# A change to a kernel

A Trainium2 kernel in raw Bass. Each change is traced through the code before it is run; then its result is given, and at the end why.

## The inputs

From the reference program:

~~~python
D_MODEL = 1024
BATCH = 1
SEQ = 256
DEPTH = 1
GLA_HEADS = 4
GLA_DK = 64
GLA_DV = 128
GLA_RANK = 16
GLA_TAU = 16.0
GLA_CHUNK = 64
MOBA_HEADS = 8
MOBA_HD = 64
MOBA_BLOCK = 256
MOBA_TOPK = 3
MOBA_QCHUNK = 64
ROPE_THETA = 10000.0
MIX_WIDTH = GLA_HEADS * GLA_DV + MOBA_HEADS * MOBA_HD
IN_SPLITS = (GLA_HEADS * GLA_DK, GLA_HEADS * GLA_DK, GLA_HEADS * GLA_DV, GLA_HEADS * GLA_DV,
             GLA_RANK, MOBA_HEADS * MOBA_HD, MOBA_HEADS * MOBA_HD, MOBA_HEADS * MOBA_HD)
IN_WIDTH = sum(IN_SPLITS)
PEER_HEADS = 8
PEER_NKEYS = 128
PEER_N = PEER_NKEYS * PEER_NKEYS
PEER_QDIM = 256
PEER_TOPK = 16
PEER_TOKCHUNK = 128
EPS = 1e-6
DEPTH_2 = 2
PLE_DIM = 256
BLOCK = 128
SB_HEADS = 8
SB_DIM = 64
SB_WIDTH = SB_HEADS * SB_DIM
HG_HEADS = 4
HG_DK = 128
HG_DV = 128
HG_QK = HG_HEADS * HG_DK
HG_V = HG_HEADS * HG_DV
HG_CHUNK = 64
AB_SPLITS = [SB_WIDTH] * 3 + [HG_QK] * 2 + [HG_V] * 2
AB_IN = sum(AB_SPLITS)
AB_OUT = SB_WIDTH + HG_V
SW_HEADS = 16
SW_KV_HEADS = 4
def setup_inputs(seed=0):
    out = dict(first_inputs(seed))
    for name, value in second_inputs(seed + 1).items():
        if name != "x":
            out[name + "_2"] = value
    return out
def setup_inputs(seed=0):
    import zlib
    import numpy as np
    out = dict(_drawn_inputs(seed))
    spreads = {}
    factors = {'gla_b_alpha': 2.838,
     'gla_out_norm_w': 4.944,
     'moba_q_norm_w': 8.0,
     'moba_k_norm_w': 8.0,
     'mix_scale': 5.554,
     'norm2_w': 25.589,
     'mix_norm_2': 3.925,
     'hg_out_norm_2': 7.07,
     'q_norm_2': 8.0,
     'k_norm_2': 8.0,
     'sinks_2': 64.0,
     'ffn_norm_2': 3.456,
     'ffn_conv_b_2': 3.612,
     'ple_norm_2': 64.0,
     'rel_bias_2': 4.992}
    for name, (base, spread) in spreads.items():
        noise = np.random.default_rng([zlib.crc32(name.encode()), seed]).standard_normal(out[name].shape)
        drawn = base * np.exp(spread * noise) if base else spread * noise
        out[name] = __import__('jax').numpy.asarray(drawn.astype(out[name].dtype))
    for name, factor in factors.items():
        out[name] = (out[name] * factor).astype(out[name].dtype)
    return out
~~~

## The kernel

This version passes the check below. Parts that the changes do not touch are left out, as marked.

~~~python
from contextlib import ExitStack
import numpy as np
import concourse.bass as bass
from concourse import mybir
F32 = mybir.dt.float32
F32R = mybir.dt.float32r
U32 = mybir.dt.uint32
ALU = mybir.AluOpType
ACT = mybir.ActivationFunctionType
AX = mybir.AxisListType.X
P = 128
D = 1024
S = 256
TT = S // P
KC = D // P
# ... lines 16 to 23 left out
FT = DFF // P
LEVELS = [1, 2, 4, 8, 16, 32]
BANK = 512
PLAN = [("vecs", 1), ("norm0_0", 2), ("norm0_1", 2), ("win", 2), ("gr", 1), ("conv", 1), ("relb", 1),
# ... lines 28 to 35 left out
        ("mix1", 4), ("about", 3), ("norm3_0", 2), ("about_last", 1), ("norm3_1", 2), ("up0", FT),
# ... lines 37 to 40 left out
        ("sw_P2", 2), ("sw_O1", 1), ("sw_O2", 1), ("sw_P3", 4), ("mix2", 2), ("sw_O3", 1), ("mix2b", 2)]
SW_UNITS = 4
PLAN += [("cout", 3), ("norm6_0", 2), ("cout_last", 1), ("norm6_1", 2), ("up1", FT),
         ("down1_0", 2), ("norm7_0", 2), ("down1_1", 2), ("pT1", 1), ("gate1_first", 1), ("norm7_1", 2), ("gate1_mid", 1),
         ("proj1_0", 2), ("gate1", 2), ("proj1_1", 2)]
J, N = {}, {}
_at = 0
for _name, _n in PLAN:
    J[_name], N[_name] = _at, _n
    _at += _n
END = {k: J[k] + N[k] for k in J}
def tile_job(name, n, t):
# ... lines 53 to 56 left out
    if name in ("wout", "about", "cout"):
# ... lines 58 to 69 left out
def shape_constants():
# ... lines 71 to 77 left out
    put("ident", np.eye(P))
# ... lines 79 to 87 left out
    pos = np.arange(S, dtype=np.float32).reshape(TT, P)
# ... lines 89 to 109 left out
def build(nc, a, out, at):
    ctx = ExitStack()
    with ctx:
        sems = {}
        def sem(name):
            if name not in sems:
                sems[name] = ctx.enter_context(nc.semaphore(name))
            return sems[name]
        def sb(name, shape, dt=F32):
            return ctx.enter_context(nc.sbuf_tensor(name, shape, dt))
        SLOT, HALF = 4096, 2048
        O_RAW, O_HI, O_LO, O_SCR, O_XN, O_X, O_T, O_PROJ, O_A, O_B, O_END = np.cumsum(
            [0, 2 * SLOT, 2 * SLOT, 2 * SLOT, 4096, TT * D, TT * D, KC * S, 7168, 4096, 4096]).tolist()
        base = -(-nc.sbuf_base // 64) * 64
        sb("arena", [P, O_END])
        def place(name, shape, col, dt=F32):
            return nc.alloc_sbuf_tensor_at(name, shape, dt, offset=base + 4 * col)
        RAW = place("weights_raw", [P, 2 * SLOT], O_RAW)
        WHI = place("weights_hi", [P, 2 * SLOT], O_HI, F32R)
        WLO = place("weights_lo", [P, 2 * SLOT], O_LO, F32R)
        ROWS = place("expert_rows", [P, 6 * SLOT], O_RAW)
        SCR = place("scratch", [P, 4096], O_SCR)
        XN = place("x_norm", [P, TT, D], O_XN)
# ... lines 133 to 138 stand in the diff
        HHI = place("hidden_hi", [P, FT, S], O_PROJ, F32R)
        HLO = place("hidden_lo", [P, FT, S], O_SCR, F32R)
        PROJ_RAW = place("ple_proj_raw", [P, HALF], O_SCR + 2048)
        PROJ_HI = place("ple_proj_hi", [P, HALF], O_PROJ, F32R)
        PROJ_LO = place("ple_proj_lo", [P, HALF], O_PROJ + 2048, F32R)
        A = place("work_a", [P, 4096], O_A)
        B = place("work_b", [P, 4096], O_B)
        PHI = place("ple_hi", [P, 2, S], O_B + 1024, F32R)
        PLO = place("ple_lo", [P, 2, S], O_B + 1536, F32R)
        C = sb("consts", [P, sum(n for _, n in at.values())])
        VEC = sb("vec_cols", [P, 72])
# ... lines 150 to 154 left out
        PS = ctx.enter_context(nc.psum_tensor("ps", [P, 8, BANK], F32))
# ... lines 156 to 158 left out
        ident, cum, suf, incl, ones = (const(n) for n in ("ident", "cum", "suf", "incl", "ones"))
# ... lines 160 to 188 left out
        W_GR = SCR[:, 2048:2048 + KC * GRANK].rearrange("p (c n) -> p c n", c=KC)
        W_ALPHA = SCR[0:GRANK, 2176:2432]
        GRT = SCR[0:GRANK, 2432:2688]
        W_GR_HI, W_GR_LO = (place(f"w_gr_{x}", [P, KC * GRANK], O_SCR + 2688 + n * KC * GRANK, F32R)
                            for n, x in enumerate(("hi", "lo")))
# ... lines 194 to 236 left out
        XP = PS[:, XP_BANK:XP_BANK + 2, :]
# ... lines 238 to 250 left out
        SQT = XN[:, :, :].rearrange("p t d -> p (t d)").rearrange("p (v t) -> p v t", v=8)
# ... lines 252 to 261 left out
        pe_done, evac_done = sem("pe_done"), sem("evac_done")
# ... lines 263 to 277 left out
        RING = 4
        UP_BODIES = FT // RING
# ... lines 280 to 284 left out
        def ffn_and_ple(l):
            off = 3 * l
            down = [(f"down{l}", n, (off + FT + n) % RING, down_w[l, n * 2 * P:(n + 1) * 2 * P].rearrange("(c p) n -> p c n", p=P))
                    for n in range(FP)]
            up = [(f"up{l}", n, (off + n) % RING, None) for n in range(FT)]
            at = off + FT + FP
            gate = [x for n in range(2)
                    for x in chunk(f"gate{l}", n, [(at + 2 * n + h) % RING for h in range(2)], a["ple_gate_2"][l], 512 * n)]
            return up + down + gate + [(f"proj{l}", 0, RING, a["ple_proj_2"][l].rearrange("(c p) n -> p c n", p=P))]
        PIECES = [x for n, c in enumerate(WIN_ORDER) for x in chunk("win", n, ((2, 3), (0, 1))[n % 2], w_in, in_cols[c])]
        PIECES += [x for n in range(2) for x in chunk("wout", n, ((0, 1), (2, 3))[n], a["w_out"][0], 512 * n)]
        PIECES += [("query", n, n % RING, cols512(a["peer_w_query"][0], 256 * n, 256)) for n in range(8)]
        PIECES += [x for n, c in enumerate(AB_ORDER) for x in chunk("ab", n, ((0, 1), (2, 3))[n % 2], ab_in, 512 * c)]
        PIECES += [x for n in range(2) for x in chunk("about", n, ((0, 1), (2, 3))[n], a["ab_w_out_2"][0], 512 * n)]
        PIECES += ffn_and_ple(0)
        PIECES += [x for n in range(3) for x in chunk("c", n, ((1, 2), (3, 0))[n % 2], c_in, 512 * C_ORDER[n])]
        PIECES += [x for n in range(2) for x in chunk("cout", n, ((3, 0), (1, 2))[n], a["c_w_out_2"][0], 512 * n)]
# ... lines 302 to 305 left out
        for name, n, h, src in PIECES:
            w = Piece()
            w.h, w.src, w.before = h, src, holder[h]
            w.cols = slice(h * HALF, (h + 1) * HALF)
            w.raw, w.hi, w.lo = (PROJ_RAW, PROJ_HI, PROJ_LO) if h == RING else (t[:, w.cols] for t in (RAW, WHI, WLO))
            uses[h] += 1
            dmas[h] += 2 if name.startswith("up") else 1
            w.count, w.landed = uses[h], 16 * dmas[h]
            if name.startswith("down"):
                w.used = (sem("down_used"), (FP - 1) * int(name[-1]) + n + 1) if n < FP - 1 else (pe_done, END[name + "_1"])
            elif name.startswith("up"):
# ... lines 317 to 319 left out
            elif name.startswith("proj"):
                w.used = (pe_done, END[name + "_1"])
# ... lines 322 to 327 left out
        def split_hi(eng, copy, name, n):
# ... lines 329 to 332 left out
            copy(w.hi[:, :], w.raw[:, :]).then_inc(hi_ready[w.h], 1)
        def split_lo(eng, name, n):
            w = pieces[name, n]
            eng.wait_ge(raw_loaded[w.h], w.landed)
            eng.wait_ge(hi_ready[w.h], w.count)
            eng.tensor_tensor(w.lo[:, :], w.raw[:, :], w.hi[:, :].bitcast(F32), ALU.subtract).then_inc(lo_ready[w.h], 1)
# ... lines 339 to 345 left out
        def _(sp):
# ... lines 347 to 383 left out
            sp.wait_ge(evac_done, END["relb"])
            sp.dma_start(bias_scratch.rearrange("h (t u) -> h t u", u=PER),
                         BROW[:, 0:PER].unsqueeze(1).broadcast_to([SWH, P, PER])).then_inc(sem("bias_written"), 16)
            sp.wait_ge(pe_done, END["gla_A"])
# ... lines 388 to 391 left out
            sp.wait_ge(evac_done, END["mb_O1"])
# ... lines 393 to 403 left out
            for p in halves(0):
                load("about", p)
            sp.wait_ge(pe_done, END["hg_L5"])
            sp.wait_ge(sem("h_bexp"), 1)
            for p in halves(1):
                load("about", p)
            def ffn_loads(l):
                def load_up(h, col):
                    src = up_w[l].rearrange("(c p) (g n) -> p c g n", p=P, g=2)
                    dst = RAW[:, h * HALF:(h + 1) * HALF].rearrange("p (c g n) -> p c g n", c=KC, g=2)
                    for g in range(2):
                        sp.dma_start(dst[:, :, g, :], src[:, :, g, bass.ds(col, P)]).then_inc(raw_loaded[h], 16)
                def peeled(n):
                    free(f"up{l}", n)
                    load_up(pieces[f"up{l}", n].h, n * P)
                for n in range(RING):
                    peeled(n)
                with sp.Fori(1, UP_BODIES) as i:
                    for q in range(RING):
                        w = pieces[f"up{l}", q]
                        sp.wait_ge(hi_ready[w.h], i + (w.count - 1))
                        sp.wait_ge(lo_ready[w.h], i + (w.count - 1))
                        load_up(w.h, i * (RING * P) + q * P)
                for n in range(RING * UP_BODIES, FT):
# ... lines 428 to 443 left out
            sp.wait_ge(pe_done, END["proj0_1"])
            sp.dma_start(BIAS, bass.AP(bias_scratch.tensor, P - 1, [[PER - 1, P], [P * PER, SWH], [1, 2 * P]])
                         ).then_inc(sem("bias_loaded"), 16)
            for p in range(4):
                load("cout", p)
# ... lines 449 to 455 left out
        def _(pool):
            def split(name, n):
                w = pieces[name, n]
                pool.wait_ge(raw_loaded[w.h], w.landed)
                pool.wait_ge(hi_ready[w.h], w.count)
                for c0 in range(0, HALF, BANK):
                    c = slice(c0, c0 + BANK)
                    ins = pool.tensor_tensor(w.lo[:, c], w.raw[:, c], w.hi[:, c].bitcast(F32), ALU.subtract)
                ins.then_inc(lo_ready[w.h], 1)
# ... lines 465 to 477 left out
            pool.wait_ge(pe_done, END["gla_T"])
# ... lines 479 to 489 left out
            def values(u, q, b, first=False):
                if not first:
# ... lines 492 to 501 left out
            def unit(u, q, first=False, second=False):
                hold("idx_ready", u + 1)
                for b in range(4):
                    if first and b < 2:
# ... lines 506 to 517 left out
                    if b > 0:
                        values(u, q, b - 1, first)
                    elif not first:
                        values(u - 1, 1 - q, 3, second)
            unit(0, 0, first=True)
            unit(1, 1, second=True)
            with pool.Fori(1, UNITS // 2) as i:
                unit(i * 2, 0)
                unit(i * 2 + 1, 1)
            values(UNITS - 1, 1, 3)
            pool.wait_ge(sem("rows_summed"), 4 * UNITS)
            for p in (2, 3, 5, 7, 9, 11, 13):
                split("ab", p)
            pool.wait_ge(sem("h_sufexp"), 1)
            chunk_keys(hKST, hSF, 512, hKK)
# ... lines 533 to 539 stand in the diff
                        pool.wait_ge(sem("silu_done"), i * RING + (FT * l + q + 1))
                        g, u = CT[:, q, 0:S], CT[:, q, S:2 * S]
                        hi = HHI[:, :, :].rearrange("p c t -> p (c t)")[:, bass.ds(i * (RING * S) + q * S, S)]
                        lo = HLO[:, :, :].rearrange("p c t -> p (c t)")[:, bass.ds(i * (RING * S) + q * S, S)]
                        pool.tensor_tensor(hi, g, u, ALU.mult).then_inc(sem("hidden_hi_ready"), 1)
                        pool.tensor_tensor(g, g, u, ALU.mult).then_inc(sem("hidden_full"), 1)
                        pool.wait_ge(sem("hidden_full"), i * RING + (FT * l + q + 1))
                        pool.wait_ge(sem("hidden_hi_ready"), i * RING + (FT * l + q + 1))
                        pool.tensor_tensor(lo, g, hi.bitcast(F32), ALU.subtract).then_inc(sem("hidden_ready"), 1)
                with pool.Fori(0, UP_BODIES) as i:
                    hidden(i, RING)
                hidden(UP_BODIES, FT % RING)
# ... lines 552 to 555 left out
                if l == 0:
# ... lines 557 to 559 left out
                    for p in range(4):
                        split("cout", p)
        @block.scalar
        def _(act):
# ... lines 564 to 573 left out
            def x_hi(j, col=None, pairs=PAIRS, jobs=(0, 1, 2, 3)):
                for n in jobs:
                    m = pairs[n]
                    act.wait_ge(pe_done, j + n + 1)
                    if col is None:
                        ins = act.copy(XHI[:, 2 * m:2 * m + 2, :], PS[:, (j + n) % 8, :].rearrange("p (c t) -> p c t", c=2))
                    for c in range(0 if col is None else 2):
                        f = 2 * m + c
                        ins = nc.scalar.activation(XHI[:, f, :], PS[:, (j + n) % 8, c * S:(c + 1) * S], ACT.Copy,
# ... lines 583 to 587 left out
            def norm_root(k, t, first, second):
                xn = XN_PLE if k in (4, 7) else XN
                root_of = 2 * norm_no[t] + t + 1
                norm_no[t] += 1
                act.wait_ge(*first)
# ... lines 593 to 607 left out
                for m in range(2):
                    cols = slice(m * BANK, (m + 1) * BANK)
# ... lines 610 to 612 left out
            def norm_hi(k, t):
                for half in range(2):
                    j = J[f"norm{k}_{t}"] + half
                    act.wait_ge(pe_done, j + 1)
                    for c in range(4):
                        f = 4 * half + c
                        col = NORM_COL[k] + f
                        ins = nc.scalar.activation(XHI[:, f, t * P:(t + 1) * P], PS[:, j % 8, c * P:(c + 1) * P], ACT.Copy,
                                                   scale=VEC[:, col:col + 1])
                    ins.then_inc(sem("norm_hi_ready"), 1)
            def split(name, n):
                split_hi(act, act.copy, name, n)
# ... lines 625 to 638 left out
            act.copy(W_GR_HI[:, :], SCR[:, 2048:2048 + KC * GRANK]).then_inc(sem("gr_hi_ready"), 1)
# ... lines 640 to 651 left out
            act.wait_ge(evac_done, END["gla_cum"])
# ... lines 653 to 655 left out
            act.wait_ge(evac_done, END["gla_dec"])
# ... lines 657 to 674 left out
            def weights_out(j, t, u=None):
                for m in range(2 * (t + 1)):
# ... lines 677 to 679 left out
                    act.copy(dst, PS[:, (j + m) % 8, :].rearrange("p (b t) -> p b t", b=4)).then_inc(evac_done, 1)
# ... lines 681 to 699 left out
            def residual_norm(k, name, between):
                sqrt_table()
                norm_root(k, 0, *(added(tile_job(name, n, 0)) for n in range(2)))
                norm_hi(k, 0)
                for piece in between:
                    split(*piece)
                norm_root(k, 1, *(added(tile_job(name, n, 1)) for n in range(2)))
                norm_hi(k, 1)
            mixed(0, "wout")
            residual_norm(1, "wout", [("query", 0), ("query", 1)])
# ... lines 710 to 724 left out
            def diag(u, b, wait=True):
# ... lines 726 to 728 left out
                for k in range(4):
                    ins = nc.scalar.activation(DIAG[:, b % 2, k, :], ident, ACT.Copy, scale=r_wt[:, b % 2, k:k + 1])
                ins.then_inc(sem("diag_ready"), 1)
            def act_unit(u, q, first=False, last=False):
                if not last:
                    gate_exp(u + 1)
                for b in range(4):
                    weights(u, q, b)
                    diag(u, b, wait=not (first and b < 2))
# ... lines 738 to 740 left out
            act_unit(0, 0, first=True)
            act_unit(1, 1)
            with act.Fori(1, UNITS // 2 - 1) as i:
# ... lines 744 to 748 left out
            act_unit(UNITS - 1, 1, last=True)
# ... lines 750 to 777 left out
            act.wait_ge(evac_done, END["ab_3"])
            nc.scalar.activation(hq, hq, ACT.Silu).then_inc(sem("h_silu"), 1)
            act.wait_ge(evac_done, END["sb_C"])
            nc.scalar.activation(Z0, Z0, ACT.Exp).then_inc(sem("sb_exp"), 1)
            nc.scalar.activation(Z1, Z1, ACT.Exp).then_inc(sem("sb_exp"), 1)
            act.wait_ge(evac_done, END["hg_B"])
            nc.scalar.activation(hT0, hBT, ACT.Exp).then_inc(sem("h_bexp"), 1)
            for n, L in enumerate(LEVELS):
                if n == 3:
                    act.wait_ge(evac_done, END["hg_suf"])
                    nc.scalar.activation(hSF, hSF, ACT.Exp).then_inc(sem("h_sufexp"), 1)
                    act.wait_ge(evac_done, END["ab_6b"])
                    nc.scalar.activation(hg, hg, ACT.Silu).then_inc(sem("h_silu"), 1)
                act.wait_ge(sem("h_rel"), n + 1)
                e = hE[n % 3].rearrange("p (b i) -> p b i", i=2 * L)
                nc.scalar.activation(e[:, :, L:2 * L], e[:, :, L:2 * L], ACT.Exp).then_inc(sem("h_relexp"), 1)
                nc.scalar.activation(e[:, :, 0:L], e[:, :, 0:L], ACT.Exp, scale=-1.0).then_inc(sem("h_relexp"), 1)
            for p in halves(0):
                split("about", p)
            mixed(1, "about")
# ... lines 798 to 805 stand in the diff
                        nc.scalar.activation(CT[:, q, 0:S], CT[:, q, 0:S], ACT.Silu).then_inc(sem("silu_done"), 1)
                    for q in range(tiles):
                        act.wait_ge(pe_done, i * RING + (j0 + q + 1))
                        for g in range(2):
                            ins = nc.scalar.activation(CT[:, q, g * S:(g + 1) * S], PS[:, (j0 + q) % 8, g * S:(g + 1) * S], ACT.Identity,
                                                       bias=CONV[:, l, bass.ds(i * RING + (3 * 2 * FT + g * FT + q), 1)],
                                                       scale=CONV[:, l, bass.ds(i * RING + (2 * 2 * FT + g * FT + q), 1)])
                        ins.then_inc(sem("tap2_done"), 1)
                        if more is None:
                            w = pieces[f"up{l}", q]
                            act.wait_ge(raw_loaded[w.h], i * 32 + (w.landed + 32))
                            act.copy(w.hi[:, :], w.raw[:, :]).then_inc(hi_ready[w.h], 1)
# ... lines 818 to 821 left out
                    silu(tiles - 1)
                    act.wait_ge(sem("hidden_ready"), i * RING + (FT * l + tiles))
                with act.Fori(0, UP_BODIES - 1) as i:
                    step(i, RING, None)
                ring = [(f"up{l}", n) for n in range(FT)] + [(f"down{l}", n) for n in range(FP)]
                step(UP_BODIES - 1, RING, ring[RING * UP_BODIES:])
                step(UP_BODIES, FT % RING, ring[RING * UP_BODIES + RING:])
                for n in range(RING, FP):
                    split(f"down{l}", n)
            def gate_sigmoid(l, n, t):
# ... lines 832 to 834 left out
                nc.scalar.activation(GATE[:, t, n * BANK:(n + 1) * BANK], PS[:, j % 8, :], ACT.Sigmoid).then_inc(evac_done, 1)
            def act_ple(l, k):
# ... lines 837 to 843 left out
                norm_root(k, 1, added(J[f"down{l}_1"]), added(J[f"down{l}_1"] + 1))
# ... lines 845 to 863 left out
            act_ffn(0, 3, "about")
# ... lines 865 to 872 left out
            for p in halves(0):
                split("cout", p)
            window_roots(1)
            for p in halves(1):
                split("cout", p)
# ... lines 878 to 880 left out
            x_hi(J["mix2"], jobs=(0, 1))
            x_hi(J["mix2b"] - 2, jobs=(2, 3))
            act_ffn(1, 6, "cout")
            act_ple(1, 7)
        @block.vector
        def _(v):
# ... lines 887 to 893 left out
            def bank(j):
                v.wait_ge(pe_done, j + 1)
                return PS[:, j % 8, :]
# ... lines 897 to 910 left out
            def transposed(j, n, dst, col=None):
                for m in range(n):
# ... lines 913 to 916 left out
                    else:
                        freed(nc.vector.tensor_tensor(d, src, bc(VEC[:, col + 2 * m:col + 2 * m + 2], S), ALU.mult), j + m)
# ... lines 919 to 928 left out
            def x_lo(j, col=None, pairs=PAIRS):
                v.wait_ge(evac_done, j)
                for n, m in enumerate(pairs):
# ... lines 932 to 937 left out
                    for c in range(0 if col is None else 2):
                        f = 2 * m + c
                        ins = nc.vector.scalar_tensor_tensor(out=XLO[:, f, :], in0=src[:, c * S:(c + 1) * S],
# ... lines 941 to 949 left out
            def norm_lo(k, t):
                v.wait_ge(evac_done, J[f"norm{k}_{t}"])
                for half in range(2):
                    j = J[f"norm{k}_{t}"] + half
# ... lines 954 to 964 left out
            def evac_cols(name, n, dst, behind=None, order=None, between={}):
                for m in range(n):
                    for t in range(TT):
                        c = order[m] if order else m
                        j = tile_job(name, m, t)
                        freed(nc.vector.tensor_copy(dst[:, t, c * BANK:(c + 1) * BANK], bank(j)), j)
                        if (m, t) in between:
                            between[m, t]()
                    if m + 2 < n and (name, m + 2) not in (("win", 3), ("win", 5)):
                        for p in {"c": halves(m + 2)[1:], "ab": halves(m + 2)[:1], "win": halves(m + 2)}[name]:
                            split_lo(v, name, p)
                    if behind and m in behind:
                        v.wait_ge(evac_done, j + 1)
                        behind[m]()
                v.wait_ge(evac_done, j + 1)
# ... lines 980 to 993 stand in the diff
                norm_rstd(t)
                v.wait_ge(sem("norm_rstd"), t + 1)
                for m in range(2):
                    cols = slice(m * BANK, (m + 1) * BANK)
                    nc.vector.tensor_scalar(XN[:, t, cols], X[:, t, cols], SS[:, 2 + t:3 + t], None, ALU.mult).then_inc(xn_ready[t], 1)
            for t in range(TT):
                split_lo(v, "win", t)
                norm_lo(0, t)
            v.wait_ge(sem("gr_hi_ready"), 1)
            nc.vector.tensor_tensor(W_GR_LO[:, :], SCR[:, 2048:2048 + KC * GRANK], W_GR_HI[:, :].bitcast(F32),
                                    ALU.subtract).then_inc(sem("gr_lo_ready"), 1)
            def early_tables():
                freed(nc.vector.tensor_copy(GRT, bank(J["gr"])[0:GRANK, 0:S]), J["gr"])
# ... lines 1007 to 1013 left out
            def head_norms(view, n, ss, rs, gain, rope=False, ready=None, waiting=None, between=None):
# ... lines 1015 to 1022 left out
                for t in range(TT):
                    x = view[:, t]
                    step(nc.vector.tensor_tensor(x, x, bc(rs[:, t * n:(t + 1) * n], HD), ALU.mult))
                    step(nc.vector.tensor_tensor(x, x, bc(gain, n, 1), ALU.mult), ready if t == TT - 1 else None)
# ... lines 1027 to 1039 left out
                    if between and t == 0:
                        between()
# ... lines 1042 to 1062 left out
            def head_norm(first_job, gates, dst, between=None):
                for t in range(TT):
                    freed(nc.vector.tensor_copy(OUTN[:, t], bank(first_job + t)), first_job + t, True)
                    step(nc.vector.tensor_tensor(SQ[:, t], OUTN[:, t], OUTN[:, t], ALU.mult), wait=(t == 1))
                    if between and t == 0:
                        between()
# ... lines 1069 to 1112 left out
            def moba_out(t):
                attended(t, J[f"mb_O{t}"], t, XN[:, t, 512:1024])
# ... lines 1115 to 1125 left out
            def last_splits():
                for p in halves(5):
                    split_lo(v, "win", p)
            def moba_keys():
                gla_sums()
                moba_qk(1, waiting=gla_scaled, between=last_splits)
# ... lines 1132 to 1155 left out
            head_norm(J["gla_O"], proj_in[:, :, 1024:1536], XN[:, :, 0:512])
            moba_out(1)
            x_lo(J["mix0"], MIX_COL[0], MIX_PAIRS[0])
            for p in halves(1):
                split_lo(v, "wout", p)
            residual_norm(1, "wout")
# ... lines 1162 to 1167 left out
            v.wait_ge(pe_done, END["norm1_0"])
            step(nc.vector.tensor_tensor(XN[:, 0], XN[:, 0], N2W, ALU.mult))
# ... lines 1170 to 1238 left out
            def tokens_to_psum(t):
                tokens, gain = (x.rearrange("p (m n) -> p m n", m=2) for x in (XN[:, t], N2W))
# ... lines 1241 to 1252 left out
            def first_dots(b):
                for k in range(4):
                    dot(0, b, k, XN[:, 0].rearrange("p (m n) -> p m n", m=2))
            def vec_unit(u, q, first=False, finish=True, start=True):
                for b in range(4):
                    if not (first and b < 2):
                        v.wait_ge(sem("gelu_done"), u * 4 + (b - 1))
                    for k in range(4):
                        n = 4 * b + k
                        if not (first and b < 2):
                            dot(u, b, k)
                        if n < 7 and finish and not first:
# ... lines 1265 to 1276 left out
            split_lo(v, "query", 4)
            query_cols(1)
            split_lo(v, "query", 5)
# ... lines 1280 to 1282 left out
            for n in range(6, 8):
                split_lo(v, "query", n)
# ... lines 1285 to 1298 left out
            vec_unit(0, 0, first=True)
            vec_unit(1, 1)
            with v.Fori(1, PH // 2) as i:
# ... lines 1302 to 1305 left out
            with v.Fori(PH // 2, UNITS // 2 - 1) as i:
# ... lines 1307 to 1315 left out
            for p in halves(0):
                split_lo(v, "ab", p)
# ... lines 1318 to 1320 left out
            hq, hf, hi, hg = (proj_ab[:, :, 1536 + 512 * n:2048 + 512 * n] for n in range(4))
# ... lines 1322 to 1330 left out
            def relative(n):
                L, bt, e, _, _ = level(n)
                ref = bt[:, :, L - 1:L].broadcast_to([P, 4 * S // (2 * L), 2 * L])
                step(nc.vector.tensor_tensor(e, bt, ref, ALU.subtract), "h_rel")
            def operands(n):
                L, _, e, qv, kv = level(n)
# ... lines 1337 to 1348 left out
            def sb_logits():
                at_add = at["before_add"][0]
                for m in range(6):
                    j = J["sb_Z"] + m
                    heads, cols = (2, S) if m < 4 else (4, P)
# ... lines 1354 to 1394 left out
            for t in range(TT):
                j = J["sb_O"] + t
                freed(nc.vector.tensor_copy(XN[:, t, 0:512], bank(j)), j)
            v.wait_ge(sem("h_bexp"), 1)
            step(nc.vector.tensor_tensor(hQB, hQT, hT0, ALU.mult), "h_qb", False)
            for t in range(TT):
                j = J["hg_D"] + t
                freed(nc.vector.tensor_tensor(AT[:, t], bank(j).rearrange("p (h n) -> p h n", h=4), bc(ident, 4, 1), ALU.mult), j, True)
# ... lines 1403 to 1412 left out
            hg_states()
            operands(4)
            mask_level(3)
            operands(5)
            mask_level(4)
            mask_level(5)
            v.sem_inc(sem("state_ready"))
            split_lo(v, "about", 0)
            v.wait_ge(sem("gates_gained"), 2 * TT)
            head_norm(J["hg_O"], hg, XN[:, :, 512:1024], lambda: split_lo(v, "about", 1))
            x_lo(J["mix1"])
# ... lines 1424 to 1430 stand in the diff
                    for q in range(tiles):
                        v.wait_ge(sem("tap2_done"), i * RING + (FT * l + q + 1))
                        for tap in (1, 0):
                            n = 2 - tap
                            if tap == 0:
                                v.wait_ge(sem("tap1_done"), i * RING + (FT * l + q + 1))
                            for g in range(2):
                                d = CT[:, q, g * S + n:(g + 1) * S]
                                ins = nc.vector.scalar_tensor_tensor(
                                    out=d, in0=PS[:, (j0 + q) % 8, g * S:(g + 1) * S - n],
                                    scalar=CONV[:, l, bass.ds(i * RING + (tap * 2 * FT + g * FT + q), 1)], in1=d,
                                    op0=ALU.mult, op1=ALU.add)
                            ins.then_inc(sem("tap1_done") if tap else evac_done, 1)
                        if more is None:
                            w = pieces[f"up{l}", q]
                            v.wait_ge(hi_ready[w.h], i + (w.count + 1))
                            nc.vector.tensor_tensor(w.lo[:, :], w.raw[:, :], w.hi[:, :].bitcast(F32),
                                                    ALU.subtract).then_inc(lo_ready[w.h], 1)
                        else:
                            split_lo(v, *more[q])
                with v.Fori(0, UP_BODIES - 1) as i:
                    conv(i, RING, None)
                ring = [(f"up{l}", n) for n in range(FT)] + [(f"down{l}", n) for n in range(FP)]
                conv(UP_BODIES - 1, RING, ring[RING * UP_BODIES:])
                conv(UP_BODIES, FT % RING, ring[RING * UP_BODIES + RING:])
                for n in range(RING, FP):
                    split_lo(v, f"down{l}", n)
            def ple_add(l, t):
                for m in range(2):
                    j = J[f"proj{l}_{t}"] + m
# ... lines 1461 to 1464 left out
            def vec_ple(l, k):
# ... lines 1466 to 1469 left out
                for m in range(2):
                    residual(J[f"down{l}_1"] + m, 1, m)
# ... lines 1472 to 1476 left out
                split_lo(v, f"gate{l}", 3)
                norm_lo(k, 1)
                ple_add(l, 0)
                if l == 0:
                    norm_rstd(0)
                    split_lo(v, "c", 1)
                    norm_lo(5, 0)
                ple_add(l, 1)
                if l == 0:
                    norm_rstd(1)
                    split_lo(v, "c", 3)
            vec_ffn(0, 3, "about")
            vec_ple(0, 4)
            def window_norm(block, t, ready=None):
# ... lines 1491 to 1498 left out
                step(nc.vector.tensor_tensor(x, x, bc(QK_GAIN[3 if block == 2 else 2], n, 1), ALU.mult), ready)
# ... lines 1500 to 1512 left out
            for p in halves(2):
                split_lo(v, "c", p)
# ... lines 1515 to 1524 left out
            first = att_no[0]
# ... lines 1526 to 1530 left out
            def window_sums(u):
                attended(first + u, None, u % 2, None, sinks=u + 1)
            def window_out(u):
                t, g = u % 2, u // 2
                attended(first + u, J[f"sw_O{u}"], t, XN[:, t, g * 512:(g + 1) * 512])
# ... lines 1536 to 1547 left out
            x_lo(J["mix2"], pairs=(0, 1))
            window_out(3)
            x_lo(J["mix2b"], pairs=(2, 3))
            vec_ffn(1, 6, "cout")
            vec_ple(1, 7)
        @block.tensor
        def _(pe):
            def bank(j):
                if j >= 8:
                    pe.wait_ge(evac_done, j - 7)
                return PS[:, j % 8, :]
            def spin(j, n, cols=S):
                b = bank(j)
                for _ in range(n):
                    pe.matmul(b[:, 0:cols], ident, C[:, 0:cols], start=True, stop=True)
            def transposes(j, blocks):
                b = bank(j)
                for n, src in enumerate(blocks):
                    ins = pe.transpose(b[:, n * P:(n + 1) * P], src, ident)
                ins.then_inc(pe_done, 1)
            def mixed_T(k, attended, recurrences):
                if k:
                    pe.wait_ge(evac_done, attended)
                for n, m in enumerate(MIX_PAIRS[k]):
                    if n == (2 if k else 0) and recurrences:
                        if k:
                            spin(J[f"mix{k}"] + n, 9)
# ... lines 1575 to 1577 left out
                    transposes(J[f"mix{k}"] + n, [XN[:, t, (2 * m + c) * P:(2 * m + c + 1) * P] for c in range(2) for t in range(TT)])
            xn_no = [0, 0]
            def norm_T(k, t):
                xn = XN_PLE if k in (4, 7) else XN
                for half in range(2):
                    xn_no[t] += 1
                    pe.wait_ge(xn_ready[t], xn_no[t])
                    transposes(J[f"norm{k}_{t}"] + half, [xn[:, t, (4 * half + c) * P:(4 * half + c + 1) * P] for c in range(4)])
            def product(o, x, w, first, last):
                pe.matmul(o, x[0], w[0], start=first, stop=False)
                pe.matmul(o, x[0], w[1], start=False, stop=False)
                return pe.matmul(o, x[1], w[0], start=False, stop=last)
            def xs(c, rows):
                return XHI[:, c, rows], XLO[:, c, rows]
            def split_weights(name, n, c):
                w = pieces[name, n]
                pe.wait_ge(lo_ready[w.h], w.count)
                return part(w.hi, c), part(w.lo, c)
            def dense_tile(name, n, t, x_ready=(None, None), between=None):
                j = tile_job(name, n, t)
                b = bank(j)
                for half in range(2):
                    if half and between:
                        between()
                    if x_ready[half] is not None:
                        pe.wait_ge(evac_done, x_ready[half])
                    hi, lo = split_weights(name, 2 * n + half, 4)
                    for c in range(4):
                        f = 4 * half + c
                        ins = product(b, xs(f, slice(t * P, (t + 1) * P)), (hi[:, c, :], lo[:, c, :]), f == 0, f == KC - 1)
                ins.then_inc(pe_done, 1)
            def normed(k, t):
                return J[f"norm{k}_{t}"] + 1, J[f"norm{k}_{t}"] + 2
# ... lines 1611 to 1617 stand in the diff
                norm_T(k, 0)
                dense_tile(name, 1, 1)
                if behind:
# ... lines 1621 to 1626 stand in the diff
            for t in range(TT):
                norm_T(0, t)
            spin(J["win"], 8, P)
            for t in range(TT):
                dense_tile("win", 0, t, normed(0, t))
            b = bank(J["gr"])
            pe.wait_ge(sem("gr_lo_ready"), 1)
            gr_hi, gr_lo = (x[:, :].rearrange("p (c n) -> p c n", c=KC) for x in (W_GR_HI, W_GR_LO))
            for c in range(KC):
                ins = product(b[0:GRANK, 0:S], (gr_hi[:, c, :], gr_lo[:, c, :]), xs(c, slice(0, S)), c == 0, c == KC - 1)
            ins.then_inc(pe_done, 1)
            pe.wait_ge(sem("conv_loaded"), 16 * 6)
            for n in range(4):
                ins = pe.transpose(bank(J["conv"])[:, n * 4 * FT:(n + 1) * 4 * FT], CROW[n][:, :], ident[0:4 * FT, 0:4 * FT])
# ... lines 1641 to 1644 left out
            pe.wait_ge(evac_done, END["gr"])
# ... lines 1646 to 1727 left out
            pe.wait_ge(evac_done, END["mb_T"])
            for t in range(TT):
                moba_logits(t)
            pe.wait_ge(evac_done, END["gla_T"])
# ... lines 1732 to 1739 left out
            spin(J["mb_O0"], 5)
# ... lines 1741 to 1744 left out
            spin(J["mix0"], 3)
            mixed_T(0, END["mb_O1"], 1)
            spin(J["wout"], 3)
# ... lines 1748 to 1751 left out
            residual_dense("wout", 1, (END["mix0"], None), subkeys, idle=2)
            spin(J["query"], 5)
            pe.wait_ge(evac_done, END["norm1_1"])
            def queries(m):
                hi, lo = split_weights("query", m, KC)
                b = bank(query_job(m))
                for q in range(2):
                    w0 = q * P
                    for c in range(KC):
                        ins = product(b[:, q * S:(q + 1) * S], (hi[:, c, w0:w0 + P], lo[:, c, w0:w0 + P]), xs(c, slice(0, S)),
                                      c == 0, c == KC - 1)
# ... lines 1763 to 1778 left out
            def sum_rows(u, t, last=False):
                for b in range(4):
                    if last and b == 2:
                        for _ in range(4):
                            for acc in accs:
                                pe.matmul(acc[:, 0:S], zeros, C[:, 0:S], start=False, stop=False, skip_group_check=True)
                    pe.wait_ge(sem("diag_ready"), u * 4 + (b + 1))
                    for k in range(4):
                        n = 4 * b + k
                        pe.wait_ge(v_loaded[n], u * 16 + 16)
                        for m in range(2):
                            ins = pe.matmul(PS[:, (J[f"peer_{t}"] + m) % 8, :], DIAG[:, b % 2, k, :],
                                            vbuf[n][:, m * BANK:(m + 1) * BANK], start=False, stop=False, skip_group_check=True)
                    ins.then_inc(sem("rows_summed"), 1)
            for t in range(TT):
# ... lines 1794 to 1796 left out
                with pe.Fori(t * PH // 2, (t + 1) * PH // 2 - t) as i:
# ... lines 1798 to 1803 left out
                for acc in accs:
                    pe.matmul(acc[:, 0:P], zeros, ident, start=False, stop=True, skip_group_check=True).then_inc(pe_done, 1)
            dense_tile("ab", 0, 0, normed(2, 0))
            norm_T(2, 1)
            spin(J["ab_0b"], 4)
# ... lines 1809 to 1811 left out
            pe.wait_ge(evac_done, END["ab_1"])
            qk_T(J["sb_T"], columns(proj_ab, 0, 8))
            dense_tile("ab", 2, 1)
            pe.wait_ge(evac_done, END["sb_T"])
            for m in range(4):
                b = bank(J["sb_Z"] + m)
                for n in range(2):
                    h = 2 * m + n
                    ins = pe.matmul(b[:, n * S:(n + 1) * S], KZT[:, h, 0:P], SQT[:, h // 2, :], start=True, stop=True)
                ins.then_inc(pe_done, 1)
            for m in range(2):
                b = bank(J["sb_Z"] + 4 + m)
                for n in range(4):
                    h = 4 * m + n
                    ins = pe.matmul(b[:, n * P:(n + 1) * P], KZT[:, h, P:S], SQT[:, h // 2, P:S], start=True, stop=True)
# ... lines 1827 to 1831 left out
            for m in range(4):
                b = bank(J["sb_C"] + m)
                pe.matmul(b, incl, SP_BANKS[m], start=True, stop=False, skip_group_check=True)
                pe.matmul(b.rearrange("p (h t) -> p h t", h=2)[:, :, P:S], ones, L1[:, 2 * m:2 * m + 2, :],
# ... lines 1836 to 1842 left out
            for m in range(2):
                b = bank(J["hg_B"] + m)
                for n in range(2):
                    for t in range(TT):
                        h = 2 * m + n
                        ins = pe.matmul(b[:, n * S + t * P:n * S + (t + 1) * P], proj_ab[:, t, 2048 + h * P:2048 + (h + 1) * P],
# ... lines 1849 to 1868 left out
            pe.wait_ge(evac_done, END["hg_T"])
            for t in range(TT):
                b = bank(J["hg_D"] + t)
                for h in range(4):
                    o = h * S + t * P
                    ins = pe.matmul(b[:, h * P:(h + 1) * P], hKT[:, o:o + P], hQT[:, o:o + P], start=True, stop=True)
                ins.then_inc(pe_done, 1)
            def level(n):
                pe.wait_ge(sem("h_lev"), 2 * n + 2)
                e = hE[n % 3]
                for t in range(TT):
                    b = bank(J[f"hg_L{n}"] + t)
                    for h in range(4):
                        o = h * S + t * P
                        ins = pe.matmul(b[:, h * P:(h + 1) * P], e[:, o:o + P], e[:, o:o + P], start=True, stop=True)
                    ins.then_inc(pe_done, 1)
            def hgrn_values(t, h):
                return proj_ab[:, t, 2560 + h * P:2560 + (h + 1) * P]
            for n, idle in enumerate((8, 0, 2)):
                spin(J[f"hg_L{n}"], idle)
                level(n)
            updates(J["hg_U"], 1, lambda c, h: KSC[:, c, h * P:(h + 1) * P], hgrn_values)
            for n, idle in ((3, 0), (4, 8), (5, 0)):
                spin(J[f"hg_L{n}"], idle)
                level(n)
            pe.wait_ge(sem("h_qb"), 1)
# ... lines 1895 to 1917 stand in the diff
                    pe.wait_ge(sem("hidden_ready"), FT * l + 2 * n + 2)
                    hi, lo = split_weights(f"down{l}", n, 2)
                    rows = slice(t * P, (t + 1) * P)
                    accs = [bank(J[f"down{l}_{t}"] + m) for m in range(2)]
                    for r in range(2):
                        c = 2 * n + r
                        for m in range(2):
                            cols = slice(m * BANK, (m + 1) * BANK)
                            ins = product(accs[m], (HHI[:, c, rows], HLO[:, c, rows]), (hi[:, r, cols], lo[:, r, cols]),
                                          c == 0, c == FT - 1)
                            if c == FT - 1:
# ... lines 1929 to 1940 left out
            def ple(l, k):
# ... lines 1942 to 1946 left out
                def proj(t):
                    hi, lo = split_weights(f"proj{l}", 0, 2)
                    pe.wait_ge(evac_done, END[f"pT{l}"])
                    rows = slice(t * P, (t + 1) * P)
                    for m in range(2):
                        cols = slice(m * BANK, (m + 1) * BANK)
                        b = bank(J[f"proj{l}_{t}"] + m)
                        for c in range(2):
                            ins = product(b, (PHI[:, c, rows], PLO[:, c, rows]), (hi[:, c, cols], lo[:, c, cols]), c == 0, c == 1)
# ... lines 1956 to 1966 left out
            spin(J["c"], 5)
# ... lines 1968 to 1976 left out
            def window_logits(u):
                t, g = u % 2, u // 2
                pe.wait_ge(evac_done, END[f"sw_Q{g}"])
# ... lines 1980 to 1987 left out
            def window_mixed(g, j):
                pe.wait_ge(evac_done, END[f"sw_O{2 * g + 1}"])
                qk_T(j, columns_of_tiles(4 * g))
            def columns_of_tiles(c0):
                return [lambda t, c=c: XN[:, t, c * P:(c + 1) * P] for c in range(c0, c0 + 4)]
# ... lines 1993 to 1995 left out
            spin(J["sw_Q1"], 7)
            window_queries(1)
            window_logits(1)
            spin(J["sw_P0"], 3)
            window_T(0)
            spin(J["sw_O0"], 3)
            window_out(0)
            window_logits(2)
            spin(J["sw_P1"], 1)
            window_T(1)
            window_logits(3)
            spin(J["sw_P2"], 1)
            window_T(2)
            window_out(1)
            window_out(2)
# ... lines 2011 to 2017 stand in the diff
        'mix_scale', 'w_out', 'norm2_w', 'peer_w_query', 'peer_subkeys', 'peer_u', 'peer_v', 'p_2', 'mix_norm_2',
        'ab_w_in_2', 'hg_out_norm_2', 'ab_w_out_2', 'c_w_in_2', 'q_norm_2', 'k_norm_2', 'sinks_2',
        'rel_bias_2', 'c_w_out_2', 'ffn_norm_2', 'ffn_up_2', 'ffn_conv_2', 'ffn_conv_b_2', 'ffn_down_2',
        'ple_norm_2', 'ple_gate_2', 'ple_proj_2']
def kernel(**inputs):
    import numpy as _np
    import concourse.bacc as _bacc
    from concourse.bass_utils import run_bass_kernel_spmd as _run
    nc = _bacc.Bacc("TRN2", target_bir_lowering=False, num_devices=1)
    small, at, levels, onehot, outside = shape_constants()
    arrays, aps = {}, {}
# ... lines 2029 to 2033 left out
    out = nc.dram_tensor("out_0", (1, S, D), F32, kind="ExternalOutput").ap()
# ... lines 2035 to 2037 left out
~~~

## The check

Each version is built for the chip and then run in the instruction-level simulator with its race detector on. The run must end, and the outputs must be finite and agree with the reference within bounds. A version can fail by a data race, a semaphore race, a deadlock, NaN or inf, wrong values, a read of memory that it has not written, or a refusal by the build. The simulator fills memory that was never written with NaN and refuses most reads of bytes that still belong to an earlier tile.

## Change 1, to the kernel above

~~~diff
--- before.py
+++ after.py
@@ -133,6 +133,7 @@
         X = place("x_res", [P, TT, D], O_X)
         T = place("work_t", [P, KC * S], O_T)
         XHI = place("x_normT_hi", [P, KC, S], O_T, F32R)
+        UP_TOKENS = XN[:, 0, :]
         XN_PLE = place("x_norm_ple", [P, TT, D], O_SCR)
         XLO = place("x_normT_lo", [P, KC, S], O_B + 2048, F32R)
         PROJ = place("proj", [P, 7168], O_PROJ)
@@ -533,7 +534,7 @@
             pool.wait_ge(sem("h_silu"), 2)
             gated_gain(HG_GAIN, proj_ab[:, :, 3072:3584])
             for l in range(2):
-                for n in range(RING):
+                for n in range(2, RING):
                     split(f"up{l}", n)
                 def hidden(i, tiles):
                     for q in range(tiles):
@@ -798,8 +799,17 @@
             def act_ffn(l, k, name):
                 j0 = J[f"up{l}"]
                 residual_norm(k, name, [(f"up{l}", 0), (f"up{l}", 1)])
-                for n in range(2, RING):
-                    split(f"up{l}", n)
+                def up_copy(n):
+                    p, t = n % 2, n // 2
+                    act.wait_ge(sem("up_tokens_done"), 4 * l + n + 1)
+                    act.copy(UP_TOKENS[:, (2 * p + t) * S:(2 * p + t + 1) * S],
+                             PS[:, (j0 + RING + p) % 8, t * S:(t + 1) * S]).then_inc(sem("up_copied"), 1)
+                up_copy(0)
+                split(f"up{l}", 2)
+                up_copy(1)
+                up_copy(2)
+                split(f"up{l}", 3)
+                up_copy(3)
                 def step(i, tiles, more):
                     def silu(q):
                         act.wait_ge(evac_done, i * RING + (j0 + q + 1))
@@ -980,14 +990,18 @@
             def residual(j, t, m):
                 d = X[:, t, m * BANK:(m + 1) * BANK]
                 freed(nc.vector.tensor_tensor(d, bank(j), d, ALU.add), j)
-            def residual_norm(k, name):
+            def residual_norm(k, name, behind=None, last=None):
                 for n in range(2):
                     residual(tile_job(name, n, 0), 0, n)
                 norm_rstd(0)
                 residual(tile_job(name, 0, 1), 1, 0)
                 norm_lo(k, 0)
+                if behind:
+                    split_lo(v, *behind)
                 residual(tile_job(name, 1, 1), 1, 1)
                 norm_rstd(1)
+                if last:
+                    split_lo(v, *last)
             step(nc.vector.memset(SS[:, 95:96], EPS), "eps_ready")
             freed(nc.vector.tensor_copy(VEC[:, :], bank(J["vecs"])[:, 0:72]), J["vecs"], wait=True)
             for t in range(TT):
@@ -1424,7 +1438,7 @@
             for p in halves(1):
                 split_lo(v, "about", p)
             def vec_ffn(l, k, name):
-                residual_norm(k, name)
+                residual_norm(k, name, (f"up{l}", 0), (f"up{l}", 1))
                 norm_lo(k, 1)
                 j0 = J[f"up{l}"]
                 def conv(i, tiles, more):
@@ -1611,7 +1625,7 @@
             def dense_chunk(name, n):
                 for t in range(TT):
                     dense_tile(name, n, t)
-            def residual_dense(name, k, ready, behind=None, between=None, idle=5):
+            def residual_dense(name, k, ready, behind=None, between=None, behind_norm=None, idle=0):
                 dense_tile(name, 0, 0, ready, between)
                 dense_tile(name, 1, 0)
                 dense_tile(name, 0, 1)
@@ -1621,6 +1635,8 @@
                     behind()
                 spin(J[f"norm{k}_1"], idle)
                 norm_T(k, 1)
+                if behind_norm:
+                    behind_norm()
             pe.wait_ge(sem("ident_loaded"), 16)
             pe.wait_ge(sem("vec_loaded"), 16 * 6)
             pe.transpose(PS[:, J["vecs"], 0:72], VROW[0:72, :], ident[0:72, 0:72]).then_inc(pe_done, 1)
@@ -1895,23 +1911,45 @@
             outputs(J["hg_O"], 1, hgrn_values, lambda t, h, par: hQB[:, h * S + t * P + par * CH:h * S + t * P + (par + 1) * CH])
             mixed_T(1, END["sb_O"], 2)
             spin(J["about"], 3)
-            residual_dense("about", 3, (END["mix1"], None))
+            def up_tokens(l, p, t):
+                hi, lo = split_weights(f"up{l}", p, KC)
+                b = bank(J[f"up{l}"] + RING + p)
+                pe.wait_ge(evac_done, END[f"norm{(3, 6)[l]}_{t}"])
+                for c in range(KC):
+                    ins = product(b[:, t * S:(t + 1) * S], xs(c, slice(t * P, (t + 1) * P)), (hi[:, c, :], lo[:, c, :]),
+                                  c == 0, c == KC - 1)
+                ins.then_inc(sem("up_tokens_done"), 1)
+            def up_columns(l, p):
+                b = bank(J[f"up{l}"] + p)
+                pe.wait_ge(sem("up_copied"), 4 * l + 3 + p)
+                for g in range(2):
+                    for t in range(TT):
+                        o = (2 * p + t) * S + g * P
+                        ins = pe.transpose(b[:, g * S + t * P:g * S + (t + 1) * P], UP_TOKENS[:, o:o + P], ident)
+                ins.then_inc(pe_done, 1)
+            residual_dense("about", 3, (END["mix1"], None), lambda: up_tokens(0, 0, 0), behind_norm=lambda: up_tokens(0, 1, 0))
             def ffn(l, k, ple):
-                spin(J[f"up{l}"], 5)
-                pe.wait_ge(evac_done, END[f"norm{k}_1"])
                 j0 = J[f"up{l}"]
-                def up_tiles(i, tiles):
-                    for q in range(tiles):
+                def up_tiles(i, tiles, first=0, inside=None):
+                    for q in range(first, tiles):
                         w = pieces[f"up{l}", q]
                         pe.wait_ge(lo_ready[w.h], i + w.count)
                         hi, lo = (part(t, KC).rearrange("p c (g n) -> p c g n", g=2) for t in (w.hi, w.lo))
                         pe.wait_ge(evac_done, i * RING + (j0 + q - RING + 1))
                         for g in range(2):
+                            if g and inside and q == first:
+                                inside()
                             for c in range(KC):
                                 ins = product(PS[:, (j0 + q) % 8, g * S:(g + 1) * S], (hi[:, c, g, :], lo[:, c, g, :]),
                                               xs(c, slice(0, S)), c == 0, c == KC - 1)
                         ins.then_inc(pe_done, 1)
-                with pe.Fori(0, UP_BODIES) as i:
+                def turned():
+                    for p in range(2):
+                        up_columns(l, p)
+                for p in range(2):
+                    up_tokens(l, p, 1)
+                up_tiles(0, RING, 2, turned)
+                with pe.Fori(1, UP_BODIES) as i:
                     up_tiles(i, RING)
                 up_tiles(UP_BODIES, FT % RING)
                 def down_tile(n, t):
@@ -2011,7 +2049,8 @@
             window_T(3)
             window_mixed(0, J["mix2"])
             window_out(3)
-            residual_dense("cout", 6, (END["mix2"], END["mix2b"]), between=lambda: window_mixed(1, J["mix2b"]))
+            residual_dense("cout", 6, (END["mix2"], END["mix2b"]), lambda: up_tokens(1, 0, 0),
+                           lambda: window_mixed(1, J["mix2b"]), lambda: up_tokens(1, 1, 0))
             ffn(1, 6, 7)
             ple(1, 7)
 _INS = ['x', 'norm1_w', 'w_in', 'gla_w_alpha', 'gla_b_alpha', 'gla_out_norm_w', 'moba_q_norm_w', 'moba_k_norm_w',
~~~

### Trace

1. The hunks, in order.
- H1: new view `UP_TOKENS = XN[:, 0, :]`, 1024 fp32 columns of XN.
- H2: Pool low-splits only `up` pieces 2 and 3; pieces 0 and 1 leave it.
- H3: ScalarE gets `up_copy(0..3)`, PSUM banks `j0+4+p` into UP_TOKENS, waiting on `up_tokens_done`, raising `up_copied`, interleaved with the high splits of pieces 2, 3.
- H4, H5: VectorE low-splits `up` 0 after `norm_lo(k, 0)` and `up` 1 after `norm_rstd(1)`.
- H6, H7: `residual_dense` gains `behind_norm`; default `idle` 5 becomes 0.
- H8: TensorE `up_tokens`, `up_columns`; body 0 peeled with `first=2`; `Fori(1, UP_BODIES)`; the `spin` and the wait `evac_done >= END[norm{k}_1]` are removed.
- H9: layer 1 passes the same hooks positionally.

2. Positions. PLAN gives `norm3_0`(2), `about_last`(1), `norm3_1`(2), `up0`. With j0 = J[up0]: norm_1 = j0-2, j0-1; about_last = j0-3; norm_0 = j0-5, j0-4; about = j0-8..j0-6. Layer 1 has the same shape. H9 maps behind = `up_tokens(1,0,0)`, between = `window_mixed`, behind_norm = `up_tokens(1,1,0)`, matching the signature. TensorE order: dense tiles, `norm_T(k,0)`, last tile, U(0,0), `norm_T(k,1)`, U(1,0), U(0,1), U(1,1), q=2 g=0, columns p=0, p=1, q=2 g=1, q=3.

3. Are banks j0+4 and j0+5 free when first written? `bank(j0+4)` waits `evac_done >= j0-3`, so job j0-4 (same bank mod 8) is evacuated. `bank(j0+5)` waits `>= j0-2`, covering j0-3, VectorE's last `residual`. No job up to j0+3 maps onto these banks. The wait `END[norm_0]` = j0-3 covers XHI/XLO of tile 0. Closed.

4. Deadlock? U(0,0) needs `lo_ready` of piece 0. VectorE issues it after `norm_lo(k,0)`, needing `hi_ready`, which ScalarE raises in `between` after `norm_hi(k,0)`; all depend only on `norm_T(k,0)`, issued earlier. VectorE then does residual(1,1), whose tile precedes U(0,0), and `norm_rstd(1)`, so `norm_T(k,1)` proceeds. U(1,0) needs piece 1's low split, placed after `norm_rstd(1)` and before `norm_lo(k,1)`, with no TensorE dependence. ScalarE: `norm_hi(k,1)` needs `norm_T(k,1)` only; then the copies wait 1..4 in TensorE's order. Piece 2 high split sits after copy 0, piece 3 after copy 2; Pool lows follow. `up_columns` waits copies 3, 4, which need U tiles and, ahead of them on ScalarE, the high splits of pieces 2 and 3. No cycle. The load waits `free(...)` are left out.

5. Index match. TensorE raises `up_tokens_done` as (p,t) = (0,0),(1,0),(0,1),(1,1). `up_copy(n)` uses p = n%2, t = n//2: the same sequence. Destination column (2p+t)·256: n=0→0, 1→512, 2→256, 3→768. `up_columns(p=0)` reads 0..511 and waits `4l+3` (n=0 and 2 done); p=1 reads 512..1023 and waits `4l+4`. Layer 1 counts 5..8, consistent. `hi[:, c, :]` is 2048/8 = 256 columns ordered (g n), so `o = (2p+t)·S + g·P` picks half g, transposed into `g·S + t·P`, the layout the old matmuls produced. Moving size 256 fp32r, output half a bank: legal.

6. `pe_done` order. Columns p=0 gives j0+1, p=1 j0+2, then q=2 finishes with j0+3, q=3 j0+4. Matmuls complete in program order (the Trainium skill, PSUM). The q=2 group g=0 closes before `inside()`; transposes go to banks j0, j0+1, other banks. `bank(j0)` waits j0-7, `bank(j0+1)` j0-6: their earlier jobs are evacuated. q=2 waits `evac_done >= j0-1`; its bank held job j0-6. The removed wait on END[norm_1] = j0 is replaced by `up_tokens(l,p,1)`, which precedes every full-width `xs` read. Counts unchanged.

7. UP_TOKENS overwriting XN[:,0]. Copy 0 follows U(0,0), which TensorE issues after `norm_T(k,0)`, the last reader of XN[:,0]; `up_tokens_done` orders it. VectorE's `norm_rstd(1)` concerns tile 1. `norm_root` body is left out. Later writers of XN[:,0] (norm 5, window output) come after many `pe_done` counts. In layer 1, `window_mixed(1)` reads XN before norm6_0. Closed.

8. Bank j0+4 shared between ScalarE and TensorE. `up_copy(0)` reads `PS[:, (j0+4)%8, 0:256]` on all 128 partitions after `up_tokens_done >= 4l+1`. U(0,1) writes `b[:, 256:512]` of that same bank. Does TensorE wait for copy 0? Its waits are `lo_ready` piece 0, `evac_done >= j0-3`, and `evac_done >= j0`. There is no `up_copied` wait. Is the chain transitive? `evac_done` j0 comes from VectorE `norm_lo(k,1)`, which follows `norm_hi(k,1)` at most. On ScalarE `up_copy(0)` is issued after `residual_norm`, that is after `norm_hi(k,1)`. So nothing that U(0,1) waits for comes after copy 0. Timing: `norm_hi(k,1)` ends, ScalarE starts copy 0; VectorE meanwhile finishes `norm_lo` second half, then TensorE starts. The copy of 256 columns probably ends first, but no semaphore orders it.

9. The same on bank j0+5. `up_copy(1)` reads columns 0:256 after count 2, behind `split(up 2)`, which waits for a DMA and copies 2048 columns (about 2 µs). U(1,1) writes columns 256:512 of bank j0+5 straight after U(0,1), with no wait beyond those already met. U(0,1) starts shortly after `norm_hi(k,1)` and runs 24 matmuls of 256 columns, about 3 to 5 µs. Copy 1 falls about 2.5 µs or more after `norm_hi`, so overlap with U(1,1) in time is close; unordered in any case. The Trainium skill, "PSUM — Partial Sum Buffer", states that two engines on one bank and quadrant collide even on disjoint columns, and that guarding goes by bank. The byte ranges are disjoint, so only a bank-level check sees it; the listed failures include a PSUM bank conflict. `start=True` clears bits only, so copied data itself survives.

10. Reuse of banks j0+4, j0+5 by body i=1: q=0 writes bank j0+4 after `up_columns` waited `up_copied >= 4l+4`, so all four copies are complete. Closed by that wait.

11. Weight ring. Reloading raw waits `hi_ready`, `lo_ready`, counts unchanged, one low increment per piece as before. ScalarE rewrites `w.hi` of piece 0 after `pe_done >= j0+1`, after U(0,1) and U(1,1). Piece 1: j0+2, likewise. VectorE's early low split of piece 0 overwrites WLO half 0, previously `about` piece 0 (l=0); the last `about` tile uses pieces 2, 3 (halves 2, 3). For l=1 offset 3: `up1` 0 takes half 3, `cout` chunk 0 holds halves 3, 0, used by tiles already evacuated by residual(0,1). It also waits `hi_ready`, as Pool did. No new hazard.

12. Transposes in `up_columns` write bank j0 while ScalarE copy 3 reads bank j0+5 and q=2 uses j0+2: distinct banks.

13. Weighing. Counts, indices and liveness hold. The fault is steps 8 and 9: ScalarE reads of banks j0+4, j0+5 unordered against TensorE writes to the other half, present on every schedule as a missing order, first met in layer 0. A pass is possible only if the detector compares bytes or actual overlap in time. The forecast is a PSUM bank conflict.

Verdict before the run: it fails with a data race (chance of passing: 30 in 100).

### Result

The version failed with a data race.

~~~text
PsumBankConflict: PSUM bank conflict (core 0): PE WRITE(ps) and the earlier Activation READ(ps) both use PSUM bank 6, partitions 0-31, and nothing orders them: the earlier instruction is Activation instruction #830 and engine PE is only synchronized with Activation instructions through #829.
Prior Instruction I-2229 : ACT TensorCopy wait:S[up_tokens_done]>=1 out=[dt.float32@x_norm_54_set:[[2048, 128], [1, 256]]] in=[dt.float32@ps_set+3072:[[4096, 128], [1, 256]]]  update:S[up_copied]++1
Current Instruction I-8099 :  PE Matmult wait:S[evac_done]>=162 out=[dt.float32@ps_set+3328:[[4096, 128], [1, 256]]] in=[dt.float32r@weights_hi_50_set:[[8192, 128], [1, 256]], dt.float32r@x_normT_hi_57_set+128:[[2048, 128], [1, 128]]] start_tensor_calc=True stop_tensor_calc=False tile_size=(128, 128) tile_position=(0, 0) 
~~~

## Trying a fix

Step 8, with step 9 for bank j0+5: I-2229 is `up_copy(0)`, I-8099 is `up_tokens(0, 0, 1)`; `evac_done>=162` gives j0 = 162, hence bank 6. Each `t == 1` half must wait for `up_copied` of its own bank's first copy, in both layers.

~~~diff
--- before.py
+++ after.py
@@ -1916,4 +1916,6 @@
                 b = bank(J[f"up{l}"] + RING + p)
                 pe.wait_ge(evac_done, END[f"norm{(3, 6)[l]}_{t}"])
+                if t:
+                    pe.wait_ge(sem("up_copied"), 4 * l + p + 1)
                 for c in range(KC):
                     ins = product(b[:, t * S:(t + 1) * S], xs(c, slice(t * P, (t + 1) * P)), (hi[:, c, :], lo[:, c, :]),
~~~

Counts 4l+1 and 4l+2 are exactly copies 0 and 1, the readers of banks j0+4 and j0+5. Copy 1 stands behind the high split of `up` 2, whose slot belonged to a dense chunk already issued, so no cycle appears. Copies 2 and 3 are covered by `up_columns`. The remaining risk is a second fault in left-out lines, such as `free` or the norm bodies, hidden by the first. Chance of passing: 85 in 100.

The patched version passed the check.

The pass confirms that waiting for `up_copied` removes the reported conflict; layer 1 and bank j0+5 were not tested alone, nor was anything run on a chip. The patch cures the fault. It also puts `up_tokens(l, 1, 1)` behind `split(f"up{l}", 2)`, since copy 1 follows that split on ScalarE. The wait could instead stand in `ffn`. The try's claim that no cycle appears rests in part on lines left out: the body of `free` and the waits at the start of `split_hi`.

## Why change 1 failed

The rule comes from the Trainium skill, "PSUM — Partial Sum Buffer": two engines must not use one bank and quadrant at once, even on disjoint columns. Before the change TensorE filled both halves of an `up` bank before raising `pe_done`, and reused that bank only behind `evac_done`.

On a chip (not run), an overlap in time would raise `PSUM_COLLISION` and could corrupt the copy.

The trace in hindsight. The forecast before the run of change 1 was right, and step 8 decided it. The result settles the doubt of steps 9 and 13: the detector checks order per bank and quadrant, not bytes.

Step 4 is false at "with no TensorE dependence": piece 1's low split follows `residual(tile_job(name, 1, 1), 1, 1)`, whose `bank(j)` waits `pe_done >= j0-2`. That tile is issued earlier, so no cycle arises.

Step 10 is false at "q=0 writes bank j0+4": `up_tiles` writes `PS[:, (j0 + q) % 8, ...]` whatever i is, so body 1 uses banks j0 to j0+3 again; the `up_copied` wait guards later jobs instead. Step 9 is false at "the listed failures include a PSUM bank conflict": the check's list names a data race, under which the conflict was reported.

Step 8's link from `evac_done` to `norm_hi(k,1)` rested on left-out lines; the message's #829 fits it. Steps 4 and 7 also rested on left-out lines, and the timings in steps 8 and 9 were guesses. Step 9's missing order on bank j0+5 was never reported by a run; the patched version supplies it with the same added wait.

To carry over. When a change packs two matmul results into halves of one PSUM bank and another engine copies the first half out, check that the copy and the matmul into the second half are ordered, directly or through a chain: either the matmul waits for the copy to complete, or the copy waits for the matmul. This holds wherever the two touch the same 32-partition quadrant of the bank; disjoint columns give no protection.
